# A change to a kernel

A Trainium2 kernel in raw Bass. Each change is traced through the code before it is run; then its result is given, and at the end why.

## The inputs

From the reference program:

~~~python
D_MODEL = 1024
BATCH = 1
SEQ = 256
DEPTH = 2
DEC_BATCH = 8
DEC_SEQ = 4
PAST_LEN = 2048
PAGE_SIZE = 128
N_A_LAYERS = (DEPTH + 1) // 2
N_B_LAYERS = DEPTH // 2
N_VRES = max(N_B_LAYERS - 1, 0)
CHUNK = 128
A_WIDTH = 2 * D_MODEL
A_GROUPS = 8
A_GROUP_DIM = A_WIDTH // A_GROUPS
HEAD_DIM = 64
N_HEADS = D_MODEL // HEAD_DIM
LORA_W = 64
LORA_A = 64
LORA_V = 32
LORA_G = 160
D_FF = 2816
N_EXPERTS = 8
TOP_K = 2
RMS_EPS = 1e-6
LN_EPS = 1e-5
GN_EPS = 64e-5
kernel_name = "gmlp_chunk_rwkv7_hybrid_step"
~~~

The reference program's inputs, by name, type and shape:

~~~text
x_prompt: float32 [1, 256, 1024]
x_sample: float32 [8, 4, 1024]
state_shift: float32 [1, 8, 1024]
state_wkv: float32 [1, 8, 16, 64, 64]
norm_mix_g: float32 [2, 1024]
norm_ffn_g: float32 [2, 1024]
norm_out_g: float32 [1024]
a_w_in: float32 [1, 1024, 4096]
a_b_in: float32 [1, 4096]
a_ln_g: float32 [1, 2048]
a_ln_b: float32 [1, 2048]
a_w_s: float32 [1, 8, 128, 128]
a_b_s: float32 [1, 8, 128]
a_w_out: float32 [1, 2048, 1024]
b_mu: float32 [1, 6, 1024]
b_w_rkv: float32 [1, 3, 1024, 1024]
b_w0: float32 [1, 1024]
b_w1: float32 [1, 1024, 64]
b_w2: float32 [1, 64, 1024]
b_a0: float32 [1, 1024]
b_a1: float32 [1, 1024, 64]
b_a2: float32 [1, 64, 1024]
b_v0: float32 [0, 1024]
b_v1: float32 [0, 1024, 32]
b_v2: float32 [0, 32, 1024]
b_g1: float32 [1, 1024, 160]
b_g2: float32 [1, 160, 1024]
b_k_k: float32 [1, 1024]
b_k_a: float32 [1, 1024]
b_r_k: float32 [1, 16, 64]
b_lnx_g: float32 [1, 1024]
b_lnx_b: float32 [1, 1024]
b_w_out: float32 [1, 1024, 1024]
f_w_gate: float32 [1, 1024, 2816]
f_w_up: float32 [1, 1024, 2816]
f_w_down: float32 [1, 2816, 1024]
m_router: float32 [1, 1024, 8]
m_w_gate: float32 [1, 8, 1024, 2816]
m_w_up: float32 [1, 8, 1024, 2816]
m_w_down: float32 [1, 8, 2816, 1024]
~~~

## The kernel

This version passes the check below. Parts that the changes do not touch are left out, as marked.

~~~python
from contextlib import ExitStack
import concourse.bass as bass
from concourse import mybir
ALU = mybir.AluOpType
ACT = mybir.ActivationFunctionType
AX_X = mybir.AxisListType.X
F32 = mybir.dt.float32
F32R = mybir.dt.float32r
I32 = mybir.dt.int32
U32 = mybir.dt.uint32
P = 128
D, DC = 1024, 8
NP_, NB, NS = 256, 8, 4
SMP = NB * NS
T = NP_ + SMP
TILES = ((0, 128), (128, 128), (256, 32))
# ... lines 17 to 20 left out
LW, LG = 64, 160
E_, CAP = 8, 96
# ... lines 23 to 26 left out
SLOT = 2048
RING = 4
MRING = 8
ARENA = 49328
FRING = 3
HRING = 3
EPIECES = 33
ALL = E_ * EPIECES
def trunk_kernel(nc, a, out):
    with ExitStack() as ctx:
# ... lines 37 to 40 left out
        banks = [ctx.enter_context(nc.psum_tensor(f"bank{i}", [P, 512], F32)) for i in range(8)]
        xT = sb("xT", [P, DC, T])
        vec = sb("vec", [P, 256])
        vecrows = sb("vecrows", [P, 2, P])
        omka = sb("omka", [P, DC])
        ident = sb("ident", [P, P])
        ones = sb("ones", [P, P])
        halves = sb("halves", [P, P])
        eps = sb("eps", [P, 3])
        rt = sb("rt", [P, T])
        rinv = sb("rinv", [P, T])
        with nc.sbuf_tensor("arena", [P, ARENA], F32) as arena:
# ... lines 53 to 84 left out
        with ExitStack() as third:
            third.enter_context(nc.sbuf_tensor("skip_f", [P, 19712], F32))
            vP = third.enter_context(nc.sbuf_tensor("vP", [P, AC, T], F32))
        ering = sb("ering", [P, MRING, SLOT])
        wH = sb("wH", [P, HRING, SLOT], F32R)
        wL = sb("wL", [P, HRING, SLOT], F32R)
        with nc.sbuf_tensor("hrow", [P, 4, D], F32) as hrow:
            hrow = hrow[:, 1:4, :]
        hH, hL = [sb(name, [P, FC, CAP], F32R) for name in ("hH", "hL")]
        with nc.sbuf_tensor("ytk", [P, 3, 2, D], F32) as ytk:
            pass
        rows2 = sb("xrow", [P, 2, D])
        xrow = rows2[0:CAP]
        xgH, xgL = [sb(name, [P, DC, 2 * CAP], F32R) for name in ("xgH", "xgL")]
        ytk_rest = sb("ytk_rest", [P, 4 * D - 4 * DC * CAP])
        emem = sb("emem", [P, 1024])
        xtk = sb("xtk", [P, 3, D])
        yS = sb("yS", [P, D])
# ... lines 103 to 105 left out
        Sx = sb("Sx", [P, 3, 2 * CAP])
        Dh = nc.dram_tensor("token_rows", (T, D), F32, kind="Internal").ap()
# ... lines 108 to 111 left out
        def tokens(off, chunks=DC):
            return view(off, chunks * T, "p (c t) -> p c t", c=chunks)
        def slot(i, pattern, parts=P, n=SLOT, off=0, **kw):
            return view(i * SLOT + off, n, pattern, parts=parts, **kw)
        B = [RING * SLOT + DC * T * k for k in range(10)]
        TOK = B[9] + DC * T
        CHN = TOK + 9 * D
# ... lines 119 to 121 left out
        col, at = {}, 0
# ... lines 123 to 126 left out
        def vcol(name, c):
            return vec[:, col[name] + c:col[name] + c + 1]
# ... lines 129 to 150 left out
        kT, vfT, aT, dT = tokens(B[6]), tokens(B[7]), tokens(B[8]), tokens(B[9])
# ... lines 152 to 166 left out
        XT = view(B[0], 2 * D, "p (i h t) -> p i h t", i=2, h=H)
        X = view(B[0] + 2048, D, "p (h t) -> p h t", h=H)
# ... lines 169 to 176 left out
        lw1 = view(CHN + 3072, T, parts=LW)
        la1 = view(CHN + 3072 + T, T)[LW:P]
# ... lines 179 to 185 left out
        router = view(CHN + 7560, 64, "p (k e) -> p k e", k=DC)
# ... lines 187 to 193 left out
        W1q = view(CHN + 4096, 512, parts=2 * SMP)
        Qs = view(CHN + 4608, 256, "p (q r t) -> p q r t", q=4, r=2)
# ... lines 196 to 202 stand in the diff
        slots_i = eview(128, CAP)
        exp_i = eview(224, E_)
# ... lines 205 to 208 left out
        logit, top, topi, topf = rt3(0), rt3(1), rt3(2, U32), rt3(3)
        oh1, gate, chosen, place, wts = rt3(4), rt3(5), rt3(6), rt3(7), rt3(8)
        most = eview(rbase + 300, 2)
        most_i = eview(rbase + 302, 1).bitcast(I32)
        tokid = eview(rbase + 304, 3)
        pk = eview(rbase + 308, 6, "p (i k) -> p i k", i=3)
        pk1, pk2, pk3 = [eview(rbase + 316 + 8 * k, 6, "p (i k) -> p i k", i=3) for k in range(3)]
        ci = eview(rbase + 340, 6, "p (i k) -> p i k", i=3).bitcast(I32)
        ixi = eview(rbase + 348, E_).bitcast(I32)
# ... lines 218 to 223 stand in the diff
        LAST = E_ - 1
        psel = eview(rbase + 368, 48, "p (i k e) -> p i k e", i=3, k=2)
        S = {}
        for name in """const pool_order vec_in x_in wsS_in vec_ready tr_ready xt_ready sq_ready
# ... lines 228 to 230 left out
            lo1_ready lo1_done lo2_ready lo2_done kvr_ready kvr_done kk_raw kk_sq kn_ready kn_root kk_chain
# ... lines 232 to 238 stand in the diff
            S[name] = sem(name)
        landed = [sem(f"landed{i}") for i in range(MRING)]
# ... lines 241 to 283 left out
        for n, (loads, _, _) in enumerate(pieces):
            sums[n % RING] += 16 * len(loads)
            arrival.append(sums[n % RING])
        dense = sums + [16, 16, 16, 0]
# ... lines 288 to 292 left out
        def norm_pe(k, sq):
            nc.tensor.wait_ge(S["sq_sum"], (DC - 2) * k)
            nc.tensor.matmul(banks[6][:, 0:T], ones[:, :], sq[:, 0, :], start=True, stop=False)
            nc.tensor.wait_ge(S["sq_ready"], DC * k)
            nc.tensor.matmul(banks[6][:, 0:T], ones[:, :], sq[:, DC - 1, :], start=False, stop=True) \
                .then_inc(S["norm_sum"], 1)
# ... lines 299 to 303 left out
                nc.gpsimd.tensor_tensor(sq[:, 0, :], sq[:, 0, :], sq[:, c, :], ALU.add).then_inc(S["sq_sum"], 1)
        def norm_square(k, sq, c):
            nc.scalar.wait_ge(S["xt_ready"], DC * k + c + 1)
            nc.scalar.activation(sq[:, c, :], xT[:, c, :], ACT.Square).then_inc(S["sq_ready"], 1)
# ... lines 308 to 311 left out
        def norm_act(k, sq):
            for c in range(DC):
                norm_square(k, sq, c)
            nc.scalar.wait_ge(S["norm_sum"], k)
            nc.scalar.activation(rt[:, :], banks[6][:, 0:T], ACT.Ln, bias=eps[:, 0:1],
                                 scale=1.0 / D).then_inc(S["rms_ready"], 1)
            nc.scalar.wait_ge(S["rms_ready"], k)
            nc.scalar.activation(rinv[:, :], rt[:, :], ACT.Exp, scale=-0.5).then_inc(S["rinv_ready"], 1)
        def norm_dve(k, gain, dst):
            nc.vector.wait_ge(S["rinv_ready"], k)
            for c in range(DC):
                nc.vector.scalar_tensor_tensor(
                    out=dst[:, c, :], in0=xT[:, c, :], scalar=vec[:, gain + c:gain + c + 1],
                    in1=rinv[:, :], op0=ALU.mult, op1=ALU.mult).then_inc(S["h_ready"], 1)
# ... lines 326 to 380 left out
        def q_wait(eng, what, k):
            name, value = q_at[what, k]
# ... lines 383 to 404 stand in the diff
        TRANSPOSE_AT = (5, 9, 13, 17, 20, 22)
        BON = (6, 7, 0, 1, 2, 3, 6, 7)
# ... lines 407 to 412 stand in the diff
            return slice(64 * h2, 64 * h2 + 64)
        def bc(ap, axis, shape):
            return ap.unsqueeze(axis).to_broadcast(shape)
# ... lines 416 to 429 left out
        def _(sp):
# ... lines 431 to 461 left out
            for st in steps:
# ... lines 463 to 468 left out
                if st[0] == "q_st":
                    p = st[1]
                    q_wait(sp, "q_so", p)
                    sp.dma_start(out["wkv_sample"][0, :, 2 * p:2 * p + 2].rearrange("b h i j -> (h i) b j"), nat[p]) \
                        .then_inc(S["q_out"], 16)
# ... lines 474 to 480 stand in the diff
                sp.wait_ge(S["e_ya"], rd * E_ + (e + 1))
                sp.wait_ge(S["e_yd"], rd * E_ + (e + 1))
                sp.dma_start(Dy[CAP * e:CAP * e + CAP, :], yS[0:CAP, :]).then_inc(S["e_yout"], 16)
            def e_round(rd):
# ... lines 485 to 497 stand in the diff
                sp.dma_start(dst, ytk[0:n, i, 0, :]).then_inc(S["y_out"], 16)
# ... lines 499 to 518 left out
        def _(pool):
            g = nc.gpsimd
            count = [0]
            def step(ins):
                count[0] += 1
                ins.then_inc(S["pool_order"], 1)
                pool.wait_ge(S["pool_order"], count[0])
# ... lines 526 to 634 left out
            for i in range(3):
                g.iota(tokid[:, i:i + 1], pattern=[[0, 1]], base=P * i, channel_multiplier=1,
# ... lines 637 to 642 stand in the diff
            pool.dma_start(outg[:, :], a["norm_out_g"].rearrange("(o n) -> o n", o=1).to_broadcast([P, D])) \
                .then_inc(S["edge_rows"], 16)
# ... lines 645 to 656 stand in the diff
                                         in_offset=bass.IndirectOffsetOnAxis(ap=ixi[0:CAP, e:e + 1], axis=0)) \
                        .then_inc(S["e_rows"], 16)
# ... lines 659 to 683 left out
        def _(act):
# ... lines 685 to 795 left out
            s_.activation(lw1, banks[0][0:LW, 0:T], ACT.Tanh).then_inc(S["lo1_done"], 1)
            s_.activation(la1, banks[0][LW:P, 0:T], ACT.Copy).then_inc(S["lo1_done"], 1)
# ... lines 798 to 812 stand in the diff
# ... lines 813 to 831 left out
            for st in steps:
# ... lines 833 to 908 left out
                elif k == "gx":
                    act.wait_ge(S["gn_root"], DC)
                    for c in range(DC):
# ... lines 912 to 932 stand in the diff
                    s_.activation(xgH[:, 4 * j:4 * j + 4, CAP * (e % 2):CAP * (e % 2) + CAP],
                                  banks[2 + j][:, 0:4 * CAP].rearrange("p (c s) -> p c s", c=4),
                                  ACT.Copy).then_inc(S["e_xga"], 1)
            def e_result(rd, e):
                act.wait_ge(S["e_piece"], rd * ALL + (e + 1) * EPIECES)
# ... lines 938 to 953 stand in the diff
# ... lines 954 to 1023 left out
        def _(dve):
# ... lines 1025 to 1043 left out
            v.tensor_copy(vec[:, 0:P], banks[7][:, 0:P]).then_inc(S["vec_ready"], 1)
# ... lines 1045 to 1073 left out
                v.tensor_copy(xT[:, c, :], banks[4 + c % 2][:, 0:T]).then_inc(S["xt_ready"], 1)
# ... lines 1075 to 1088 left out
                    v.tensor_copy(vec[:, P:VEC_N], banks[7][:, 0:VEC_N - P]).then_inc(S["vec_ready"], 1)
# ... lines 1090 to 1136 left out
                v.scalar_tensor_tensor(out=fxL[:, c, :], in0=xT[:, c, :], scalar=vcol("norm_ffn_g", c),
                                       in1=fxH[:, c, :].bitcast(F32), op0=ALU.mult, op1=ALU.subtract).then_inc(S["f_xl"], 1)
# ... lines 1139 to 1144 left out
                v.tensor_tensor(xT[:, c, :], banks[c % 4][:, 0:T], xT[:, c, :], ALU.add).then_inc(S["xt_ready"], 1)
# ... lines 1146 to 1152 left out
                v.tensor_tensor(xT[:, c, :], sgF[:, c % 4, :], xT[:, c, :], ALU.add).then_inc(S["xt_ready"], 1)
# ... lines 1154 to 1268 left out
            for st in steps:
# ... lines 1270 to 1345 left out
                elif k == "gate":
                    c = st[1]
                    if c + 2 < DC:
                        gn_scale(c + 2)
# ... lines 1350 to 1359 stand in the diff
                ins.then_inc(S["r_chain"], 1)
            def steps_done():
                dve.wait_ge(S["r_chain"], chain[0])
# ... lines 1363 to 1372 stand in the diff
            steps_done()
# ... lines 1374 to 1381 left out
            steps_done()
            for i, (_, n) in enumerate(TILES):
# ... lines 1384 to 1417 stand in the diff
                    o = CAP * (e % 2)
                    v.tensor_tensor(xgL[:, 4 * j:4 * j + 4, o:o + CAP],
                                    banks[2 + j][:, 0:4 * CAP].rearrange("p (c s) -> p c s", c=4),
                                    xgH[:, 4 * j:4 * j + 4, o:o + CAP].bitcast(F32), ALU.subtract).then_inc(S["e_xgd"], 1)
            def e_result(rd, e):
                dve.wait_ge(S["e_piece"], rd * ALL + (e + 1) * EPIECES)
                if not main(rd) or e:
                    dve.wait_ge(S["e_yout"], rd * 16 * E_ + 16 * e - (0 if main(rd) else 16))
                v.tensor_copy(yS[0:CAP, 512:1024], banks[5][0:CAP, :]).then_inc(S["e_yd"], 1)
            def c_index(rd):
                base = 0 if main(rd) else rd * 4 + 1
                trash = (LAST if main(rd) else E_) * CAP
                v.tensor_scalar(pk1, pk, 0.0, None, ALU.is_ge).then_inc(S["c_chain"], 1)
                dve.wait_ge(S["c_chain"], base + 1)
                v.scalar_tensor_tensor(out=pk2, in0=pk, scalar=float(CAP), in1=pk1, op0=ALU.is_lt, op1=ALU.mult) \
                    .then_inc(S["c_chain"], 1)
                v.scalar_tensor_tensor(out=pk3, in0=topf[:, :, 0:2], scalar=float(CAP), in1=pk, op0=ALU.mult,
                                       op1=ALU.add).then_inc(S["c_chain"], 1)
                dve.wait_ge(S["c_chain"], base + 3)
                if main(rd):
                    v.scalar_tensor_tensor(out=pk2, in0=topf[:, :, 0:2], scalar=float(LAST), in1=pk2, op0=ALU.is_lt,
                                           op1=ALU.mult).then_inc(S["c_chain"], 1)
                    dve.wait_ge(S["c_chain"], base + 4)
                v.scalar_tensor_tensor(out=pk1, in0=pk3, scalar=-float(trash), in1=pk2, op0=ALU.add, op1=ALU.mult) \
                    .then_inc(S["c_chain"], 1)
                dve.wait_ge(S["c_chain"], base + (5 if main(rd) else 4))
                v.tensor_scalar(ci, pk1, float(trash), None, ALU.add).then_inc(S["c_idx"], 1)
# ... lines 1445 to 1478 left out
            def combine(rd):
                for i, (_, n) in enumerate(TILES):
                    for k in range(2):
                        dve.wait_ge(S["c_in"], rd * 96 + 96)
                        if k:
# ... lines 1484 to 1513 stand in the diff
                        q = MULT_AT.index(i)
# ... lines 1515 to 1541 left out
                if not main(rd):
                    e_result(rd, E_ - 1)
# ... lines 1544 to 1550 stand in the diff
# ... lines 1551 to 1580 left out
        def _(pe):
# ... lines 1582 to 1742 left out
# ... lines 1743 to 1757 stand in the diff
# ... lines 1758 to 1778 left out
            for n in range(0, 24, 2):
                w = slot(arrived(), "p (k n) -> p k n", k=DC)
                for j in range(2):
                    if n >= 20:
# ... lines 1783 to 1797 stand in the diff
# ... lines 1798 to 1818 left out
            for st in steps:
# ... lines 1820 to 2106 left out
                elif k == "wo":
# ... lines 2108 to 2114 left out
                    for c in range(4):
                        mm = t.matmul(banks[4 + c][:, 0:T], wo[c // 2][:, k_, P * (c % 2):P * (c % 2) + P], yT[:, k_, :],
# ... lines 2117 to 2122 stand in the diff
                    c = 2 * q + j
                    for k in range(DC):
# ... lines 2125 to 2164 stand in the diff
                for i, (_, rows) in enumerate(TILES):
# ... lines 2166 to 2182 stand in the diff
                    if c % 4 == 3:
                        mm.then_inc(S["e_xtr"], 1)
            def product(dst, lhs, rhs, start, stop):
                for m, (l, r) in enumerate(((0, 0), (0, 1), (1, 0))):
                    mm = t.matmul(dst, lhs[l], rhs[r], start=(start and m == 0), stop=(stop and m == 2),
                                  skip_group_check=True)
                return mm
            def e_hidden(rd, e, q):
# ... lines 2191 to 2193 left out
                for j in range(4 if q < 5 else 2):
                    mm = t.transpose(banks[6 + q % 2][:, CAP * j:CAP * j + CAP], hS[:, q % 2, P * j:P * j + P],
                                     ident[0:CAP, 0:CAP])
                mm.then_inc(S["e_htr"], 1)
# ... lines 2198 to 2204 stand in the diff
            def last_combine(hf):
# ... lines 2206 to 2220 left out
                return down(g, 1, 1)
# ... lines 2222 to 2232 stand in the diff
                    if i in UP_AT and (not main(rd) or e or i > 2):
# ... lines 2234 to 2237 left out
                    pe.wait_ge(S["e_lo"], rd * ALL + (g + 1))
# ... lines 2239 to 2245 stand in the diff
                                         [x[:, k, :] for x in w2], kk == 0, kk == DC - 1)
# ... lines 2247 to 2268 left out
                        mm.then_inc(S["last_sx"], 1)
# ... lines 2270 to 2277 stand in the diff
                with pe.Fori(0, 2) as ps:
# ... lines 2279 to 2297 left out
~~~

## The check

Each version is built for the chip and then run in the instruction-level simulator with its race detector on. The run must end, and the outputs must be finite and agree with the reference within bounds. A version can fail by a data race, a semaphore race, a deadlock, NaN or inf, wrong values, a read of memory that it has not written, or a refusal by the build. The simulator fills memory that was never written with NaN and refuses most reads of bytes that still belong to an earlier tile.

## Change 1, to the kernel above

~~~diff
--- before.py
+++ after.py
@@ -196,7 +196,6 @@
         XTq, Xq, T1q = [view(B[0] + 4352 + 512 * k, 512, "p (h t) -> p h t", parts=2 * SMP, h=H) for k in range(3)]
         SB = slice(SMP, 2 * SMP)
         wkvo = view(CHN + 1024 + 4 * T, 512, "p (c j) -> p c j", c=DC)
-        h3T = tokens(B[8])
         def eview(off, n, pattern=None, parts=P, **kw):
             return view(off, n, pattern, parts=parts, mem=emem, **kw)
         tri = eview(0, P)
@@ -218,6 +217,8 @@
         ost = eview(rbase + 356, 9, "p (k i) -> p k i", k=3)
         w7 = eview(rbase + 476, 9, "p (k i) -> p k i", k=3)
         ost2 = eview(rbase + 486, 3)
+        lnT, rinvT, first_w = eview(760, 3), eview(764, 3), eview(768, 3)
+        gainB = rows2[:, 0, :]
         r_first = DC + 3 * 5 + 3 + 3 * 5
         SwT = view(CHN + 6848, T, parts=CAP)
         got = (rows2[:, 0, :], rows2[:, 1, :], ytk_rest)
@@ -232,7 +233,7 @@
             rk_ready rb_ready bon_ready scan_ready pc_ready tk_tr tk_act sc_ready ms_ready xt0_ready
             xt_tr x0_ready t1_ready t1_done x_ready x_done w1_ready w1_act w1_dve u_ready u_act u_dve s_ready s_scaled
             s_done y_part y_ready y_done st_out nat_in q_out gn_mean gn_yc gn_sq gn_var
-            gn_root gn_add g_ready yg_ready wo_ready r_const edge_rows r_logit r_chain r_exp r_e r_sel r_pos r_most xtk_dve
+            gn_root gn_add g_ready yg_ready wo_ready r_const edge_rows r_logit r_chain r_exp r_sel r_pos r_most x0_rows x0_high
             h_tr h_act h_dve e_sx e_ix e_it e_rows e_xtr e_xga e_xgd e_piece e_hi e_lo e_sg e_he e_htr e_hh e_hl e_ya e_yd
             e_yout hrow_out c_chain c_idx c_in c_add o_next o_std chunkv_out y_out q_pe q_act q_dve q_pool exp_ready scaled r_done rows_in
             vec2_in x_sq x_scaled last_sx""".split():
@@ -383,22 +384,26 @@
             eng.wait_ge(S[name], value)
         def x_count(i, m, f, x):
             return 18 * i + 4 * (m - 1) + (2 * f + x if m < 5 else f) + 1
+        def eslot(g):
+            return (g + RING) % MRING
+        def hslot(g):
+            return (g + 2) % HRING
         def expert_load(sp, rd, g):
             e, i = g // EPIECES, g % EPIECES
             if i < 20:
                 w = a["m_w_up" if i % 4 >= 2 else "m_w_gate"][0, e].rearrange("(k p) n -> p k n", p=P)
                 src = w[:, 4 * (i % 2):4 * (i % 2) + 4, 512 * (i // 4):512 * (i // 4) + 512]
-                dst = ering[:, g % MRING, :].rearrange("p (k n) -> p k n", k=4)
+                dst = ering[:, eslot(g), :].rearrange("p (k n) -> p k n", k=4)
             elif i < 22:
                 w = a["m_w_up" if i == 21 else "m_w_gate"][0, e].rearrange("(k p) n -> p k n", p=P)
                 src = w[:, :, 2560:FF]
-                dst = ering[:, g % MRING, :].rearrange("p (k n) -> p k n", k=DC)
+                dst = ering[:, eslot(g), :].rearrange("p (k n) -> p k n", k=DC)
             else:
                 src = a["m_w_down"][0].rearrange("e (r k p) n -> (e r) p k n", k=2, p=P)[e * 11 + (i - 22)]
-                dst = ering[:, g % MRING, :].rearrange("p (k n) -> p k n", k=2)
+                dst = ering[:, eslot(g), :].rearrange("p (k n) -> p k n", k=2)
             if not main(rd) or g >= MRING:
                 sp.wait_ge(S["e_lo"], rd * ALL + (g - MRING + 1))
-            sp.dma_start(dst, src).then_inc(landed[g % MRING], 16)
+            sp.dma_start(dst, src).then_inc(landed[eslot(g)], 16)
         SILU_AT = (2, 6, 10, 14, 18, 21)
         MULT_AT = (4, 8, 12, 16, 20, 22)
         HID_AT = (6, 10, 14, 18, 21, 23)
@@ -407,6 +412,7 @@
         GATE_AT = (0, 4, 8, 12, 16, 20)
         UP_AT = (2, 6, 10, 14, 18, 21)
         ADD_AT = (14, 17, 20, 23, 26, 29)
+        ROWS_AT = (5, 6, 7, 0, 1, 3)
         def main(rd):
             return isinstance(rd, int)
         def hrows(h2):
@@ -474,7 +480,6 @@
             sp.wait_ge(S["end_rows"], 3)
             sp.dma_start(out["wkv_prompt"][0, 0].rearrange("(c h) i j -> (h i) c j", h=2), wkvo).then_inc(S["st_out"], 16)
             stream(len(pieces) - 1, len(pieces))
-            sp.wait_ge(S["wo_ready"], DC)
             sp.wait_ge(S["yg_ready"], DC)
             sp.wait_ge(S["q_out"], 16 * DC)
             def y_store(rd, e):
@@ -485,13 +490,17 @@
                 for g in range(ALL):
                     if g > EPIECES and g % EPIECES == 12:
                         y_store(rd, g // EPIECES - 1)
+                    if main(rd) and g == RING:
+                        sp.wait_ge(S["wo_ready"], DC)
+                    if main(rd) and g == 18:
+                        rows_store()
                     expert_load(sp, rd, g)
                 if not main(rd):
                     y_store(rd, E_ - 1)
-            for i, (t0, n) in enumerate(TILES):
-                sp.wait_ge(S["h_act"], i + 1)
-                sp.wait_ge(S["h_dve"], i + 1)
-                sp.dma_start(Dh[t0:t0 + n, :], hrow[0:n, i, :]).then_inc(S["hrow_out"], 16)
+            def rows_store():
+                for i, (t0, n) in enumerate(TILES):
+                    sp.wait_ge(S["h_dve"], i + 1)
+                    sp.dma_start(Dh[t0:t0 + n, :], hrow[0:n, i, :]).then_inc(S["hrow_out"], 16)
             def store(i):
                 n = TILES[i][1]
                 dst = out["y_sample"].rearrange("b t d -> (b t) d") if i == 2 else out["y_prompt"][0, P * i:P * i + P, :]
@@ -637,6 +646,10 @@
                        allow_small_or_imprecise_dtypes=True).then_inc(S["r_const"], 1)
             g.memset(pk, 0.0).then_inc(S["r_const"], 1)
             g.memset(topf, 0.0).then_inc(S["r_const"], 1)
+            pool.wait_ge(S["rows_in"], 64)
+            pool.wait_ge(S["vec_ready"], 2)
+            gain3 = vec[:, col["norm_ffn_g"] + 8:col["norm_ffn_g"] + 16]
+            g.tensor_tensor(router, router, bc(gain3, 2, [P, DC, E_]), ALU.mult).then_inc(S["r_const"], 1)
             step(g.memset(yS[0:1, :], 0.0))
             for e in (LAST, E_):
                 pool.dma_start(Dy[CAP * e:CAP * e + 1, :], yS[0:1, :]).then_inc(S["edge_rows"], 16)
@@ -645,12 +658,14 @@
             for c in range(DC):
                 pool.wait_ge(S["r_chain"], c + 1)
                 g.tensor_tensor(yT[:, c, :], yT[:, c, :], bonT[:, c, :], ALU.add).then_inc(S["gn_add"], 1)
+            q_wait(pool, "q_so", DC - 1)
+            pool.dma_start(gainB, a["norm_ffn_g"][1:2, :].to_broadcast([P, D])).then_inc(S["edge_rows"], 16)
             norm_add(3, tokens(B[9]))
-            pool.wait_ge(S["edge_rows"], 48)
+            pool.wait_ge(S["edge_rows"], 64)
             pool.wait_ge(S["hrow_out"], 48)
             def e_round(rd):
-                for e in range(E_):
-                    pool.wait_ge(S["e_it"], rd * E_ + (e + 1))
+                for e in range(0 if rd else 1, E_):
+                    pool.wait_ge(S["e_it"], rd * E_ + e)
                     if rd or e >= 2:
                         pool.wait_ge(S["e_xtr"], rd * 2 * E_ + 2 * (e - 1))
                     g.indirect_dma_start(out=xrow[:, e % 2, :], out_offset=None, in_=Dh[:, :],
@@ -798,15 +813,18 @@
             act.wait_ge(S["lo1_ready"], 2)
             s_.activation(lg1[:, 0, :], banks[2][:, 0:T], ACT.Sigmoid).then_inc(S["lo1_done"], 1)
             s_.activation(lg1[0:LG - P, 1, :], banks[3][0:LG - P, 0:T], ACT.Sigmoid).then_inc(S["lo1_done"], 1)
-            for n in range(16):
+            def decay_rate(n):
                 act.wait_ge(S["lo2_ready"], n + 1)
-                dst, name = (dT, "b_w0") if n < 8 else (aT, "b_a0")
-                s_.activation(dst[:, n % 8, :], banks[4 + n % 4][:, 0:T], ACT.Sigmoid, bias=vcol(name, n % 8)) \
+                dst, name = (aT, "b_a0") if n % 2 else (dT, "b_w0")
+                s_.activation(dst[:, n // 2, :], banks[4 + n % 4][:, 0:T], ACT.Sigmoid, bias=vcol(name, n // 2)) \
                     .then_inc(S["lo2_done"], 1)
             for n in range(16):
                 act.wait_ge(S["kvr_ready"], n + 1)
                 dst = (kT[:, n % 8, :], vfT[:, n % 8, :])[n // 8]
                 s_.activation(dst, banks[n % 4][:, 0:T], ACT.Copy).then_inc(S["kvr_done"], 1)
+                if n < 4:
+                    for m in range(4 * n, 4 * n + 4):
+                        decay_rate(m)
                 if n == 8:
                     for c in range(DC):
                         act.wait_ge(S["kk_raw"], c + 1)
@@ -912,21 +930,11 @@
                         s_.activation(rstd[:, c, :], rstd[:, c, :], ACT.Exp, scale=-0.5).then_inc(S["gn_root"], 1)
             act.wait_ge(S["q_out"], 16 * DC)
             act.wait_ge(S["st_out"], 16)
-            norm_act(3, tokens(B[9]))
-            for n in range(0, 6, 2):
-                act.wait_ge(S["h_tr"], n + 1)
-                i, q = n // 2, n % 2
-                rows = TILES[i][1]
-                s_.activation(hrow[0:rows, i, 512 * q:512 * q + 512], banks[2 + n % 4][0:rows, :], ACT.Copy) \
-                    .then_inc(S["h_act"], 1)
-            act.wait_ge(S["r_e"], 3)
-            for i, (_, n) in enumerate(TILES):
-                s_.activation(wts[0:n, i, 1:2], wts[0:n, i, 0:1], ACT.Exp).then_inc(S["r_exp"], 1)
             def e_w_high(rd, g):
-                act.wait_ge(landed[g % MRING], dense[g % MRING] + rd * (16 * ALL // MRING) + 16 * (g // MRING + 1))
+                act.wait_ge(landed[eslot(g)], dense[eslot(g)] + rd * (16 * ALL // MRING) + 16 * (g // MRING + 1))
                 if not (main(rd) and g < HRING):
                     act.wait_ge(S["e_piece"], rd * ALL + (g - HRING + 1))
-                s_.activation(wH[:, g % HRING, :], ering[:, g % MRING, :], ACT.Copy).then_inc(S["e_hi"], 1)
+                s_.activation(wH[:, hslot(g), :], ering[:, eslot(g), :], ACT.Copy).then_inc(S["e_hi"], 1)
             def e_x_high(rd, e):
                 for j in range(2):
                     act.wait_ge(S["e_xtr"], rd * 2 * E_ + (2 * e + j + 1))
@@ -938,16 +946,44 @@
                 if not main(rd) or e:
                     act.wait_ge(S["e_yout"], rd * 16 * E_ + 16 * e - (0 if main(rd) else 16))
                 s_.activation(yS[0:CAP, 0:512], banks[4][0:CAP, :], ACT.Copy).then_inc(S["e_ya"], 1)
-            for n in range(0, 6, 2):
-                act.wait_ge(S["h_tr"], 6 + n + 1)
-                i, q = n // 2, n % 2
+            sq3 = tokens(B[9])
+            for c in range(4):
+                norm_square(3, sq3, c)
+            e_w_high(0, 0)
+            norm_square(3, sq3, 4)
+            e_w_high(0, 1)
+            for c in range(5, DC):
+                norm_square(3, sq3, c)
+            act.wait_ge(S["norm_sum"], 3)
+            for rows, lo, hi in ((P, 0, 2), (SMP, 2, 3)):
+                s_.activation(lnT[0:rows, lo:hi], banks[4][0:rows, 24 + lo:24 + hi], ACT.Ln, bias=eps[0:rows, 0:1],
+                              scale=1.0 / D).then_inc(S["rms_ready"], 1)
+            act.wait_ge(S["rms_ready"], 4)
+            for rows, lo, hi in ((P, 0, 2), (SMP, 2, 3)):
+                s_.activation(rinvT[0:rows, lo:hi], lnT[0:rows, lo:hi], ACT.Exp, scale=-0.5).then_inc(S["rinv_ready"], 1)
+            for n in range(6):
+                act.wait_ge(S["h_tr"], n + 1)
+                i, q = n % 3, n // 3
                 rows = TILES[i][1]
-                s_.activation(xtk[0:rows, i, 512 * q:512 * q + 512], banks[4 + n % 4][0:rows, :], ACT.Copy) \
+                s_.activation(xtk[0:rows, i, 512 * q:512 * q + 512], banks[ROWS_AT[n]][0:rows, :], ACT.Copy) \
                     .then_inc(S["h_act"], 1)
+            act.wait_ge(S["r_sel"], 6)
+            act.wait_ge(S["rinv_ready"], 4)
+            for i, (_, n) in enumerate(TILES):
+                s_.activation(wts[0:n, i, 1:2], wts[0:n, i, 0:1], ACT.Exp, scale=rinvT[0:n, i:i + 1]).then_inc(S["r_exp"], 1)
+            s_.preload_act_table_set("silu_and_others")
+            for c in range(DC):
+                if c % 4 == 3:
+                    act.wait_ge(S["e_xtr"], c // 4 + 1)
+                else:
+                    act.wait_ge(S["x0_rows"], c - c // 4 + 1)
+                s_.activation(xgH[:, c, 0:CAP], banks[2 + c // 4][:, CAP * (c % 4):CAP * (c % 4) + CAP], ACT.Copy,
+                              scale=vcol("norm_ffn_g", DC + c)).then_inc(S["e_xga" if c % 4 == 3 else "x0_high"], 1)
             def e_round(rd):
-                e_w_high(rd, 0)
-                e_w_high(rd, 1)
-                e_x_high(rd, 0)
+                if not main(rd):
+                    e_w_high(rd, 0)
+                    e_w_high(rd, 1)
+                    e_x_high(rd, 0)
                 for g in range(ALL):
                     e, i = g // EPIECES, g % EPIECES
                     if i == 0 and e:
@@ -1350,10 +1386,15 @@
                     dve.wait_ge(S["gn_add"], DC + c + 1)
                     dve.wait_ge(S["g_ready"], c + 1)
                     v.tensor_tensor(yT[:, c, :], banks[c % 4][:, 0:T], yT[:, c, :], ALU.mult).then_inc(S["yg_ready"], 1)
+            def e_w_low(rd, g):
+                dve.wait_ge(S["e_hi"], rd * ALL + (g + 1))
+                v.tensor_tensor(wL[:, hslot(g), :], ering[:, eslot(g), :], wH[:, hslot(g), :].bitcast(F32),
+                                ALU.subtract).then_inc(S["e_lo"], 1)
             for c in range(DC):
+                if c == 6:
+                    e_w_low(0, 0)
                 dve.wait_ge(S["wo_ready"], c + 1)
                 v.tensor_tensor(xT[:, c, :], banks[(c + 4) % 8][:, 0:T], xT[:, c, :], ALU.add).then_inc(S["xt_ready"], 1)
-            norm_dve(3, col["norm_ffn_g"] + 8, tokens(B[8]))
             chain = [DC]
             def step(ins):
                 chain[0] += 1
@@ -1363,10 +1404,10 @@
             def link(ins):
                 step(ins)
                 steps_done()
-            dve.wait_ge(S["r_const"], 9)
+            dve.wait_ge(S["r_const"], 10)
             dve.wait_ge(S["r_logit"], 1)
             for i, (_, n) in enumerate(TILES):
-                step(v.tensor_copy(logit[0:n, i, 0:8], banks[(0, 7, 1)[i]][0:n, 8 * i:8 * i + 8]))
+                step(v.tensor_copy(logit[0:n, i, 0:8], banks[4][0:n, 8 * i:8 * i + 8]))
             steps_done()
             for i, (_, n) in enumerate(TILES):
                 step(v.max(out=top[0:n, i, 0:8], in_=logit[0:n, i, 0:8]))
@@ -1384,34 +1425,34 @@
                 v.scalar_tensor_tensor(out=chosen[0:n, i, 0:8], in0=exp_i[0:n, :], scalar=topf[0:n, i, 1:2],
                                        in1=oh1[0:n, i, 0:8], op0=ALU.is_equal, op1=ALU.add).then_inc(S["r_sel"], 1)
             for i, (_, n) in enumerate(TILES):
-                v.tensor_tensor(wts[0:n, i, 0:1], top[0:n, i, 1:2], top[0:n, i, 0:1], ALU.subtract).then_inc(S["r_e"], 1)
-            for n in range(1, 6, 2):
-                dve.wait_ge(S["h_tr"], n + 1)
-                i, q = n // 2, n % 2
-                rows = TILES[i][1]
-                v.tensor_copy(hrow[0:rows, i, 512 * q:512 * q + 512], banks[2 + n % 4][0:rows, :]).then_inc(S["h_dve"], 1)
+                v.tensor_tensor(wts[0:n, i, 0:1], top[0:n, i, 1:2], top[0:n, i, 0:1], ALU.subtract).then_inc(S["r_sel"], 1)
+            dve.wait_ge(S["rinv_ready"], 4)
+            dve.wait_ge(S["r_sel"], 3)
+            for i, (_, n) in enumerate(TILES):
+                v.tensor_tensor(first_w[0:n, i:i + 1], chosen[0:n, i, 0:1], rinvT[0:n, i:i + 1], ALU.mult).then_inc(S["r_sel"], 1)
             dve.wait_ge(S["r_pos"], 1)
             for i, (_, n) in enumerate(TILES):
-                link(v.tensor_copy(place[0:n, i, 0:8], banks[1][0:n, 32 + 8 * i:40 + 8 * i]))
+                step(v.tensor_copy(place[0:n, i, 0:8], banks[4][0:n, 32 + 8 * i:40 + 8 * i]))
+            steps_done()
+            dve.wait_ge(S["r_sel"], 9)
+            for i, (_, n) in enumerate(TILES):
+                v.tensor_scalar(Sx[0:n, i, 0:CAP], slots_i[0:n, :], place[0:n, i, 0:1], first_w[0:n, i:i + 1],
+                                ALU.is_equal, ALU.mult).then_inc(S["e_sx"], 1)
             def e_slots(rd, e):
-                if not main(rd) or e >= 2:
-                    dve.wait_ge(S["e_ix"], rd * E_ + (e - 1))
+                if main(rd) and e == 2:
+                    dve.wait_ge(S["e_xtr"], 2)
+                elif not main(rd) or e > 2:
+                    dve.wait_ge(S["e_ix"], rd * E_ + (e - 2))
                 o = CAP * (e % 2)
                 for i, (_, n) in enumerate(TILES):
                     v.tensor_scalar(Sx[0:n, i, o:o + CAP], slots_i[0:n, :], place[0:n, i, e:e + 1],
                                     chosen[0:n, i, e:e + 1], ALU.is_equal, ALU.mult).then_inc(S["e_sx"], 1)
             def e_index(rd, e):
-                dve.wait_ge(S["e_ix"], rd * E_ + (e + 1))
+                dve.wait_ge(S["e_ix"], rd * E_ + e)
                 v.tensor_copy(ixi[0:CAP, e:e + 1], banks[3][0:CAP, 500:501]).then_inc(S["e_it"], 1)
-            e_slots(0, 0)
-            v.reduce_max(most[:, 0:1], banks[1][:, 64:72], AX_X).then_inc(S["r_most"], 1)
-            e_index(0, 0)
+            v.reduce_max(most[:, 0:1], banks[4][:, 64:72], AX_X).then_inc(S["r_most"], 1)
             dve.wait_ge(S["r_most"], 1)
             v.tensor_copy(most_i, most[:, 0:1]).then_inc(S["r_most"], 1)
-            def e_w_low(rd, g):
-                dve.wait_ge(S["e_hi"], rd * ALL + (g + 1))
-                v.tensor_tensor(wL[:, g % HRING, :], ering[:, g % MRING, :], wH[:, g % HRING, :].bitcast(F32),
-                                ALU.subtract).then_inc(S["e_lo"], 1)
             def e_x_low(rd, e):
                 for j in range(2):
                     dve.wait_ge(S["e_xga"], rd * 2 * E_ + (2 * e + j + 1))
@@ -1484,30 +1525,51 @@
                             dve.wait_ge(S["c_add"], rd * 6 + 6 + (2 * i + 1))
                         v.scalar_tensor_tensor(out=xtk[0:n, i, :], in0=ytk[0:n, i, k, :], scalar=wts[0:n, i, 3 + k:4 + k],
                                                in1=xtk[0:n, i, :], op0=ALU.mult, op1=ALU.add).then_inc(S["c_add"], 1)
-            for i, (_, n) in enumerate(TILES):
-                dve.wait_ge(S["r_exp"], 3)
-                link(v.tensor_scalar(wts[0:n, i, 2:3], wts[0:n, i, 1:2], 1.0, None, ALU.add))
-                link(v.reciprocal(wts[0:n, i, 3:4], wts[0:n, i, 2:3]))
-                link(v.tensor_tensor(wts[0:n, i, 4:5], wts[0:n, i, 1:2], wts[0:n, i, 3:4], ALU.mult))
-                for k in range(2):
-                    link(v.scalar_tensor_tensor(out=psel[0:n, i, k, :], in0=exp_i[0:n, :], scalar=topf[0:n, i, k:k + 1],
-                                                in1=place[0:n, i, 0:8], op0=ALU.is_equal, op1=ALU.mult,
-                                                accum_out=pk[0:n, i, k:k + 1]))
-            for n in range(1, 6, 2):
-                dve.wait_ge(S["h_tr"], 6 + n + 1)
-                i, q = n // 2, n % 2
-                rows = TILES[i][1]
-                v.tensor_copy(xtk[0:rows, i, 512 * q:512 * q + 512], banks[4 + n % 4][0:rows, :]).then_inc(S["xtk_dve"], 1)
+            def weights_chain():
+                for i, (_, n) in enumerate(TILES):
+                    dve.wait_ge(S["r_exp"], 3)
+                    link(v.tensor_scalar(wts[0:n, i, 2:3], wts[0:n, i, 1:2], 1.0, None, ALU.add))
+                    link(v.reciprocal(wts[0:n, i, 3:4], wts[0:n, i, 2:3]))
+                    link(v.tensor_tensor(wts[0:n, i, 4:5], wts[0:n, i, 1:2], wts[0:n, i, 3:4], ALU.mult))
+                    for k in range(2):
+                        link(v.scalar_tensor_tensor(out=psel[0:n, i, k, :], in0=exp_i[0:n, :], scalar=topf[0:n, i, k:k + 1],
+                                                    in1=place[0:n, i, 0:8], op0=ALU.is_equal, op1=ALU.mult,
+                                                    accum_out=pk[0:n, i, k:k + 1]))
+            def token_row(i):
+                n = TILES[i][1]
+                dve.wait_ge(S["h_act"], 6)
+                dve.wait_ge(S["edge_rows"], 64)
+                v.scalar_tensor_tensor(out=hrow[0:n, i, :], in0=xtk[0:n, i, :], scalar=rinvT[0:n, i:i + 1],
+                                       in1=gainB[0:n, :], op0=ALU.mult, op1=ALU.mult).then_inc(S["h_dve"], 1)
+            def x_low_first(j):
+                for c in range(4 * j, 4 * j + 4):
+                    if c % 4 == 3:
+                        dve.wait_ge(S["e_xga"], j + 1)
+                    else:
+                        dve.wait_ge(S["x0_high"], c - j + 1)
+                    mm = v.scalar_tensor_tensor(out=xgL[:, c, 0:CAP], in0=banks[2 + j][:, CAP * (c % 4):CAP * (c % 4) + CAP],
+                                                scalar=vcol("norm_ffn_g", DC + c), in1=xgH[:, c, 0:CAP].bitcast(F32),
+                                                op0=ALU.mult, op1=ALU.subtract)
+                mm.then_inc(S["e_xgd"], 1)
+            x_low_first(0)
+            e_w_low(0, 1)
+            x_low_first(1)
             def e_round(rd):
                 if not main(rd):
                     e_slots(rd, 0)
                     e_index(rd, 0)
-                e_w_low(rd, 0)
-                e_w_low(rd, 1)
-                e_x_low(rd, 0)
-                c_index(rd)
+                    e_w_low(rd, 0)
+                    e_w_low(rd, 1)
+                    e_x_low(rd, 0)
+                    c_index(rd)
                 for g in range(ALL):
                     e, i = g // EPIECES, g % EPIECES
+                    if main(rd) and g in (3, 5, 7):
+                        token_row((g - 3) // 2)
+                    if main(rd) and g == 10:
+                        weights_chain()
+                    if main(rd) and g == 12:
+                        c_index(rd)
                     if i == 0 and e:
                         e_result(rd, e - 1)
                     if i in MULT_AT:
@@ -1544,7 +1606,7 @@
                     combine(rd)
             e_round(0)
             assert chain[0] == r_first
-            dve.wait_ge(S["edge_rows"], 48)
+            dve.wait_ge(S["edge_rows"], 64)
             with dve.If(dve.value_load(most_i[0:1, 0:1], min_val=0, max_val=T) > CAP):
                 add_last(0)
                 add_last(1)
@@ -1743,15 +1805,14 @@
             s_ = arrived()
             w2v = (slot(s_, None, parts=LW, n=D), slot(s_, None, n=D, off=D)[LW:P])
             pe.wait_ge(S["end_rows"], 2)
-            for n in range(16):
-                if n % 8 == 0:
-                    pe.wait_ge(S["lo1_done"], n // 8 + 1)
-                if n >= 4:
-                    pe.wait_ge(S["lo2_done"], n - 3)
-                c = n % 8
-                t.matmul(banks[4 + n % 4][:, 0:T], w2v[n // 8][:, P * c:P * c + P], (lw1, la1)[n // 8],
-                         start=True, stop=True).then_inc(S["lo2_ready"], 1)
-            pe.wait_ge(S["lo1_done"], 4)
+            pe.wait_ge(S["lo1_done"], 2)
+            def decay_rate(c):
+                for half in range(2):
+                    n = 2 * c + half
+                    if n >= 4:
+                        pe.wait_ge(S["lo2_done"], n - 3)
+                    t.matmul(banks[4 + n % 4][:, 0:T], w2v[half][:, P * c:P * c + P], (lw1, la1)[half],
+                             start=True, stop=True).then_inc(S["lo2_ready"], 1)
             def bonus(c):
                 pe.wait_ge(S["rk_ready"], c + 1)
                 if 2 <= c < 6:
@@ -1783,15 +1844,20 @@
                         pe.wait_ge(S["r_done"], n + j - 19)
                     elif n >= 4:
                         pe.wait_ge(S["kvr_done"], n + j - 3)
+                    elif n == 2:
+                        pe.wait_ge(S["lo1_done"], 4)
                     m = n // 8
                     project(banks[(n + j) % 4][:, 0:T], lambda k: w[:, k, P * j:P * j + P], (m1T, m0T, m1T)[m], DC,
                             "kvr_ready", 8 + 8 * m)
+                    if n + j < 4:
+                        decay_rate(2 * (n + j))
+                        decay_rate(2 * (n + j) + 1)
                 if n == 10:
                     for c in range(DC):
                         pe.wait_ge(S["kk_sq"], c + 1)
-                        if c < 4:
-                            pe.wait_ge(S["lo2_done"], 13 + c)
-                        else:
+                        if c == 0:
+                            pe.wait_ge(S["lo2_done"], 16)
+                        elif c >= 4:
                             pe.wait_ge(S["kn_root"], c - 3)
                         t.matmul(banks[4 + c % 4][:, 0:T], halves[:, :], kkT[:, c, :], start=True, stop=True) \
                             .then_inc(S["kn_ready"], 1)
@@ -2117,6 +2183,19 @@
                                       start=(k_ == 0), stop=(k_ == DC - 1))
                         if k_ == DC - 1:
                             mm.then_inc(S["wo_ready"], 1)
+            def row_logits(c):
+                pe.wait_ge(S["xt_ready"], 3 * DC + c + 1)
+                for i, (t0, n) in enumerate(TILES):
+                    mm = t.matmul(banks[4][0:n, 8 * i:8 * i + 8], xT[:, c, t0:t0 + n], router[:, c, :],
+                                  start=(c == 0 and i == 0), stop=(c == DC - 1), skip_group_check=True)
+                return mm
+            def row_transposes(n):
+                i, q = n % 3, n // 3
+                t0, rows = TILES[i]
+                for j in range(4):
+                    mm = t.transpose(banks[ROWS_AT[n]][0:rows, P * j:P * j + P], xT[:, 4 * q + j, t0:t0 + rows], ident[:, :])
+                mm.then_inc(S["h_tr"], 1)
+            pe.wait_ge(S["r_const"], 10)
             for q in range(2, 4):
                 w = slot(arrived(), "p (k n) -> p k n", k=DC)
                 for j in range(2):
@@ -2125,40 +2204,36 @@
                         mm = t.matmul(banks[c - 4][:, 0:T], w[:, k, P * j:P * j + P], yT[:, k, :],
                                       start=(k == 0), stop=(k == DC - 1))
                     mm.then_inc(S["wo_ready"], 1)
-            pe.wait_ge(S["xt_ready"], 3 * DC + 4)
-            norm_pe(3, tokens(B[9]))
-            pe.wait_ge(S["rows_in"], 64)
-            for k in range(DC):
-                pe.wait_ge(S["h_ready"], 2 * DC + k + 1)
+                    if c < DC - 1:
+                        row_logits(2 * c - 8)
+                        row_logits(2 * c - 7)
+            row_transposes(0)
+            row_logits(DC - 2)
+            row_logits(DC - 1).then_inc(S["r_logit"], 1)
+            sq3 = tokens(B[9])
+            pe.wait_ge(S["sq_sum"], 3 * (DC - 2))
+            pe.wait_ge(S["sq_ready"], 3 * DC)
+            for c in (0, DC - 1):
                 for i, (t0, n) in enumerate(TILES):
-                    mm = t.matmul(banks[(0, 7, 1)[i]][0:n, 8 * i:8 * i + 8], h3T[:, k, t0:t0 + n], router[:, k, :],
-                                  start=(k == 0), stop=(k == DC - 1))
-            mm.then_inc(S["r_logit"], 1)
-            for n in range(6):
-                i, q = n // 2, n % 2
-                t0, rows = TILES[i]
-                if n >= 4:
-                    pe.wait_ge(S["h_act" if n % 2 == 0 else "h_dve"], 1)
-                for j in range(4):
-                    mm = t.transpose(banks[2 + n % 4][0:rows, P * j:P * j + P], h3T[:, 4 * q + j, t0:t0 + rows], ident[:, :])
-                mm.then_inc(S["h_tr"], 1)
+                    mm = t.matmul(banks[4][0:n, 24 + i:25 + i], sq3[:, c, t0:t0 + n], ones[:, 0:1],
+                                  start=False, stop=(c > 0), skip_group_check=True)
+            mm.then_inc(S["norm_sum"], 1)
+            for n in range(1, 6):
+                row_transposes(n)
             pe.wait_ge(S["r_sel"], 3)
-            pe.wait_ge(S["r_const"], 9)
             first = True
             for i, (_, n) in enumerate(TILES):
                 for j in range(i + 1):
                     nj = TILES[j][1]
                     lhs = tri[0:n, 0:n] if j == i else ones[0:nj, 0:n]
-                    t.matmul(banks[1][0:n, 32 + 8 * i:40 + 8 * i], lhs, chosen[0:nj, j, 0:8],
+                    t.matmul(banks[4][0:n, 32 + 8 * i:40 + 8 * i], lhs, chosen[0:nj, j, 0:8],
                              start=first, stop=(j == i), skip_group_check=True)
                     first = False
             for j in range(3):
                 nj = TILES[j][1]
-                mm = t.matmul(banks[1][:, 64:72], ones[0:nj, :], chosen[0:nj, j, 0:8], start=False, stop=(j == 2),
+                mm = t.matmul(banks[4][:, 64:72], ones[0:nj, :], chosen[0:nj, j, 0:8], start=False, stop=(j == 2),
                               skip_group_check=True)
             mm.then_inc(S["r_pos"], 1)
-            pe.wait_ge(S["h_act"], 3)
-            pe.wait_ge(S["h_dve"], 3)
             def e_index(rd, e):
                 pe.wait_ge(S["e_sx"], rd * 3 * E_ + 3 * (e + 1))
                 o = CAP * (e % 2)
@@ -2166,17 +2241,16 @@
                     mm = t.matmul(banks[3][0:CAP, 500:501], Sx[0:rows, i, o:o + CAP], tokid[0:rows, i:i + 1],
                                   start=(i == 0), stop=(i == 2))
                 mm.then_inc(S["e_ix"], 1)
-            e_index(0, 0)
-            for n in range(6):
-                i, q = n // 2, n % 2
-                t0, rows = TILES[i]
-                if n >= 4:
-                    pe.wait_ge(S["h_act"] if n % 2 == 0 else S["xtk_dve"], 4 if n % 2 == 0 else 1)
-                for j in range(4):
-                    mm = t.transpose(banks[4 + n % 4][0:rows, P * j:P * j + P], xT[:, 4 * q + j, t0:t0 + rows], ident[:, :])
-                mm.then_inc(S["h_tr"], 1)
+            pe.wait_ge(S["e_sx"], 3)
+            for c in range(DC):
+                if c % 4 == 0:
+                    pe.wait_ge(S["h_act"], 3 * (c // 4) + 3)
+                for i, (_, n) in enumerate(TILES):
+                    mm = t.matmul(banks[2 + c // 4][:, CAP * (c % 4):CAP * (c % 4) + CAP], xtk[0:n, i, P * c:P * c + P],
+                                  Sx[0:n, i, 0:CAP], start=(i == 0), stop=(i == 2))
+                mm.then_inc(S["e_xtr" if c % 4 == 3 else "x0_rows"], 1)
             def e_tokens(rd, e):
-                pe.wait_ge(S["e_rows"], rd * 16 * E_ + 16 * (e + 1))
+                pe.wait_ge(S["e_rows"], rd * 16 * E_ + 16 * e)
                 for c in range(DC):
                     mm = t.transpose(banks[2 + c // 4][:, CAP * (c % 4):CAP * (c % 4) + CAP],
                                      xrow[:, e % 2, P * c:P * c + P], ident[0:CAP, 0:CAP])
@@ -2198,7 +2272,7 @@
             def down(g, k, hf):
                 i = g % EPIECES
                 r = i - 22
-                w2 = [x[:, g % HRING, :].rearrange("p (k n) -> p k n", k=2) for x in (wH, wL)]
+                w2 = [x[:, hslot(g), :].rearrange("p (k n) -> p k n", k=2) for x in (wH, wL)]
                 return product(banks[4 + hf][0:CAP, :], [x[:, 2 * r + k, :] for x in (hH, hL)],
                                [x[:, k, 512 * hf:512 * hf + 512] for x in w2],
                                i == 22 and k == 0, i == 32 and k == 1)
@@ -2222,11 +2296,13 @@
             def e_round(rd):
                 if not main(rd):
                     e_index(rd, 0)
-                e_tokens(rd, 0)
+                    e_tokens(rd, 0)
                 for g in range(ALL):
                     e, i = g // EPIECES, g % EPIECES
                     o = CAP * (e % 2)
-                    if i == 0:
+                    if main(rd) and g < 2:
+                        pe.wait_ge(S["e_xgd"], g + 1)
+                    elif i == 0:
                         pe.wait_ge(S["e_xgd"], rd * 2 * E_ + 2 * (e + 1))
                     if i in GATE_AT and (not main(rd) or e or i):
                         pe.wait_ge(S["e_sg"], rd * 6 * E_ + (6 * e + GATE_AT.index(i)))
@@ -2239,7 +2315,7 @@
                     if i < 22:
                         kn, half = (4, i % 2) if i < 20 else (DC, 0)
                         b, w = ((i % 4) // 2, 512) if i < 20 else (i - 20, 256)
-                        w2 = [x[:, g % HRING, :].rearrange("p (k n) -> p k n", k=kn) for x in (wH, wL)]
+                        w2 = [x[:, hslot(g), :].rearrange("p (k n) -> p k n", k=kn) for x in (wH, wL)]
                         for k in range(kn):
                             kk = kn * half + k
                             mm = product(banks[b][0:CAP, 0:w], [x[:, kk, o:o + CAP] for x in (xgH, xgL)],
@@ -2270,8 +2346,6 @@
                 if main(rd):
                     pe.wait_ge(S["e_yd"], E_)
                     last_combine(1)
-            pe.wait_ge(S["h_act"], 6)
-            pe.wait_ge(S["xtk_dve"], 3)
             pe.wait_ge(S["r_most"], 2)
             e_round(0)
             with pe.If(pe.value_load(most_i[0:1, 0:1], min_val=0, max_val=T) > CAP):
~~~

### Trace

1. Hunks in order.
- `h3T` goes. `lnT, rinvT, first_w` are new in `emem` at 760, 764, 768; `gainB = rows2[:, 0, :]`.
- Semaphores: `r_e`, `xtk_dve` out; `x0_rows`, `x0_high` in.
- `eslot(g)=(g+4)%8`, `hslot(g)=(g+2)%3`, `ROWS_AT=(5,6,7,0,1,3)`.
- SP: `wo_ready` wait moves to `g == RING`; `rows_store()` moves to `g == 18`, inside expert round 0.
- Pool: router scaled by gain, `gainB` DMA, gathers start at expert 1.
- ACT and PE: decay-rate matmuls interleave with k/v (banks 4 to 7).
- ACT: squares, Ln/Exp per token, `xtk` copies, first `xgH` made directly.
- DVE: `e_w_low` moves up; logits, positions, counts read from bank 4; `token_row` at g=3,5,7 writes `hrow`; `weights_chain` at 10, `c_index` at 12.
- PE: `row_logits`, norm sums, positions all in bank 4; transposes of `xT`; `x0` selection matmuls in banks 2 and 3.

2. Ring slots. `eslot` gives g=0..3 slots 4..7 and g=4 slot 0; RING=4, MRING=8. `dense = sums + [16,16,16,0]` is indexed by `eslot(g)`, and so is `landed`. For g=0: 16+16 on `landed[4]`; for g=8 the same semaphore at 16+32. ALL=264 gives 33 loads per slot, so the round term 16*33 holds. `hslot` at g=0,1,2 is 2,0,1, reused at g+3, guarded by `e_piece >= g-2`. Since 264 is divisible by 8 and by 3, later rounds line up. The counts close.

3. Output projection and logits. DVE adds bank (c+4)%8 for chunk c; bank 4 is chunk 0. `row_logits(0)` waits `xt_ready >= 25`, which chunk 0's read of bank 4 increments, so the first write into bank 4 is ordered. In the loop c=4 runs logits 0 and 1, c=5 runs 2 and 3, c=6 runs 4 and 5; 6 and 7 follow. `start` is true only for c=0, i=0, on all 128 partitions, which clears the bank's bits; the Trainium skill's PSUM page says a later matmul without that flag overwrites where the bit is clear. Tiles at columns 8 and 16 therefore begin with an overwrite. Numerically this closes, and the norm columns 24 to 26 also start on clear bits.

4. Row transposes. n=0 goes to bank 5, whose chunk 1 was added before `xt_ready >= 26`, already passed. n=1..5 use banks 6, 7, 0, 1, 3, all read by chunk 7's add (`xt_ready >= 32`, waited by `row_logits(7)`). Chunk group 4q..4q+3 is final by then. `x0` in bank 2 waits `h_act >= 3` (q=0 halves) and bank 3 waits `h_act >= 6`, so the n=5 copy out of bank 3 is finished. Closed.

5. Scaling by weight and norm. Logits use raw `xT` and a gain-scaled router; ranking per token is unaffected by a positive factor. `Exp(scale=rinvT)` rescales the difference. `first_w = chosen * rinvT`, then `Sx` holds that factor at each slot and `xgH` multiplies the gain. That equals the old normalised row. `r_sel` counts 3 chosen, 3 differences, 3 `first_w`; waits are 3, 6, 9, met in DVE order. Closed.

6. Bank 4 between engines. PE issues `row_logits(DC - 1).then_inc(S["r_logit"], 1)`, then waits `sq_sum` and `sq_ready` and writes `banks[4][0:n, 24 + i:25 + i]`. DVE, after `r_logit`, reads `banks[4][0:n, 8 * i:8 * i + 8]`. Does anything order the two? PE's two waits come from Pool's and ACT's squares, which depend on `xt_ready`, not on the logit copies. Nothing does. Likewise ACT's Ln reads `banks[4][..., 24 + lo:24 + hi]` after `norm_sum`, while PE writes position columns 32 onward after only `r_sel >= 3`, which DVE reaches without ACT's Ln. The Trainium skill's PSUM page makes a TensorE write and another engine's access to the same bank and quadrant a collision even at disjoint columns. Both pairs are open. Earlier the logits lay in banks 0, 7 and 1, away from the norm's bank 6. The bytes are disjoint, so a detector that goes by bytes alone would stay silent on these.

7. Where `hrow` lies. Counting floats from the arena base: `ering` 0..16384, `wH` 16384..22528, `wL` 22528..28672. `hrow` is entered in a `with` that closes at once, and `hH`, `hL` are allocated next, from 28672. The same idiom fits `ytk`: 6144 floats equal `rows2` 2048, `xgH`+`xgL` 3072 and `ytk_rest` 1024. So `hrow[:, 1:4]` is 29696..32768. With FF=2816, FC=22, `hH` is 28672..30784 and `hL` 30784..32896. The old `1:4` skip fits too: `h3T` at B[8] ended at 28928.

8. Tile by tile: row tile 0 is 29696..30720, over `hH` chunks 10 to 21. Row tile 1 is 30720..31744, over `hH` chunk 21 and `hL` chunks 0 to 9. Row tile 2 is 31744..32768, over `hL` chunks 10 to 20. Formerly the rows were stored before the round: Pool waited `hrow_out >= 48` before any gather, PE's `e_tokens` waited `e_rows`, and every expert product followed, so `hH` and `hL` came later than the store.

9. Now: expert 0's input comes from `x0` matmuls and waits no gather. DVE runs `token_row((g - 3) // 2)` at g=3,5,7; tile 1 is written at g=5. SP's `rows_store()` stands before load 18, behind load 17, which waits `e_lo >= 10`; it then waits each `h_dve`. Who holds the first write of `hL` until the store has read? `HID_AT` is (6, 10, 14, 18, 21, 23) and `TRANSPOSE_AT` (5, 9, ...): the first hidden quarter, four chunks, fills `hL` 30784..31168, inside row tile 1. The exact hH/hL write statements are left out, but products at `i == 22` read chunks 0 and 1, so they must be written by then.

10. Can a wait in the chain carry the store? `hrow_out` is waited by Pool before its gathers; the gathers for e=1 feed `e_rows`, `e_xtr` and expert 1 only. `e_w_high(18)` waits the landing of its own load. So until load 18 has landed, the weight chain does not show that the store has read its rows. For the first quarter matters are tighter: at `HID_AT[0] = 6` DVE has not reached `token_row(2)` at g=7, while the store of tile 2 waits `h_dve >= 3`. Tile 1's store, though, needs SP past load 17, hence `e_lo >= 10`. No printed line makes the `hL` write wait for it; if the write falls at i=6 it would also destroy row values before they are stored. Open: a read of the rows by DMA against writes of the same bytes.

11. Remaining places. `gainB` sits in `rows2[:, 0]`; the expert 2 gather overwrites it after `hrow_out >= 48`, which follows the last `token_row`. `edge_rows` reaches 64 with the fourth DMA, and the waits are 64. `sq3` in B[9] (28928..31232) is under row tile 0; `token_row` follows `rinv_ready`, which follows the norm sums. `r_const` rises to 10 for the router product. Decay rates: n maps to chunk n//2, and bank n%4+4 is reused after `lo2_done >= n-3`; ACT serves four after each of k/v 0..3, PE likewise, so no cycle. These close.

12. Ranking. Counts, waits and arithmetic agree. The riskiest change is moving the `hrow` store into the round while `hrow` shares bytes with `hH`/`hL`; the old ordering through the gather is gone for expert 0. Bank 4 adds collisions met even earlier. Either way the forecast is a data race; wrong values would be its consequence. The doubt that remains is a wait in the lines left out.

Verdict before the run: it fails with a data race (chance of passing: 12 in 100).

### Result

The version failed with a data race.

~~~text
PsumBankConflict: PSUM bank conflict (core 0): DVE READ(bank4) and the earlier PE WRITE(bank4) both use PSUM bank 4, partitions 0-31, and nothing orders them: the earlier instruction is PE instruction #5511 and engine DVE is only synchronized with PE instructions through #5506.
Prior Instruction I-16497 :  PE Matmult out=[dt.float32@bank4_set+25:[[512, 128], [1, 1]]] in=[dt.float32@ones_set:[[128, 128], [1, 1]], dt.float32@arena_set+31072:[[49328, 128], [1, 128]]] start_tensor_calc=False stop_tensor_calc=True tile_size=(128, 128) tile_position=(0, 0) 
Current Instruction I-7362 : DVE TensorCopy wait:S[r_logit]>=1 out=[dt.float32@emem_set+256:[[1024, 128], [1, 8]]] in=[dt.float32@bank4_set:[[512, 128], [1, 8]]]  update:S[r_chain]++1
~~~

## Trying a fix

Step 6 found it: `r_logit` releases DVE's bank 4 copy at PE #5506, while norm write #5511 follows unwaited. Banks 2 and 3 repeat the overlap through `x0_rows` and `x0_high`. Steps 9 and 10's `hrow` storage likewise needs its store finished before hidden writes.

~~~diff
--- before.py
+++ after.py
@@ -493,5 +493,5 @@
                     if main(rd) and g == RING:
                         sp.wait_ge(S["wo_ready"], DC)
-                    if main(rd) and g == 18:
+                    if main(rd) and g == 10:
                         rows_store()
                     expert_load(sp, rd, g)
@@ -957,5 +957,5 @@
             act.wait_ge(S["norm_sum"], 3)
             for rows, lo, hi in ((P, 0, 2), (SMP, 2, 3)):
-                s_.activation(lnT[0:rows, lo:hi], banks[4][0:rows, 24 + lo:24 + hi], ACT.Ln, bias=eps[0:rows, 0:1],
+                s_.activation(lnT[0:rows, lo:hi], banks[2][0:rows, 24 + lo:24 + hi], ACT.Ln, bias=eps[0:rows, 0:1],
                               scale=1.0 / D).then_inc(S["rms_ready"], 1)
             act.wait_ge(S["rms_ready"], 4)
@@ -974,8 +974,5 @@
             s_.preload_act_table_set("silu_and_others")
             for c in range(DC):
-                if c % 4 == 3:
-                    act.wait_ge(S["e_xtr"], c // 4 + 1)
-                else:
-                    act.wait_ge(S["x0_rows"], c - c // 4 + 1)
+                act.wait_ge(S["e_xtr"], c // 4 + 1)
                 s_.activation(xgH[:, c, 0:CAP], banks[2 + c // 4][:, CAP * (c % 4):CAP * (c % 4) + CAP], ACT.Copy,
                               scale=vcol("norm_ffn_g", DC + c)).then_inc(S["e_xga" if c % 4 == 3 else "x0_high"], 1)
@@ -1544,8 +1541,5 @@
             def x_low_first(j):
                 for c in range(4 * j, 4 * j + 4):
-                    if c % 4 == 3:
-                        dve.wait_ge(S["e_xga"], j + 1)
-                    else:
-                        dve.wait_ge(S["x0_high"], c - j + 1)
+                    dve.wait_ge(S["e_xga"], j + 1)
                     mm = v.scalar_tensor_tensor(out=xgL[:, c, 0:CAP], in0=banks[2 + j][:, CAP * (c % 4):CAP * (c % 4) + CAP],
                                                 scalar=vcol("norm_ffn_g", DC + c), in1=xgH[:, c, 0:CAP].bitcast(F32),
@@ -1565,6 +1559,8 @@
                 for g in range(ALL):
                     e, i = g // EPIECES, g % EPIECES
-                    if main(rd) and g in (3, 5, 7):
-                        token_row((g - 3) // 2)
+                    if main(rd) and g in (1, 2, 3):
+                        token_row(g - 1)
+                    if main(rd) and g == 4:
+                        dve.wait_ge(S["hrow_out"], 48)
                     if main(rd) and g == 10:
                         weights_chain()
@@ -2216,6 +2212,6 @@
             for c in (0, DC - 1):
                 for i, (t0, n) in enumerate(TILES):
-                    mm = t.matmul(banks[4][0:n, 24 + i:25 + i], sq3[:, c, t0:t0 + n], ones[:, 0:1],
-                                  start=False, stop=(c > 0), skip_group_check=True)
+                    mm = t.matmul(banks[2][0:n, 24 + i:25 + i], sq3[:, c, t0:t0 + n], ones[:, 0:1],
+                                  start=(c == 0 and i == 0), stop=(c > 0), skip_group_check=True)
             mm.then_inc(S["norm_sum"], 1)
             for n in range(1, 6):
~~~

Bank 2 was freed by chunk 6's add before the norm sums, and the first `x0` write waits `h_act`, after Ln. Whole-bank waits order the `x0` readers. Rows are complete at g=3, and SP reaches its store needing only `e_lo >= 2`, so DVE's wait at g=4 should not deadlock. It precedes the first hidden product. Omitted hidden-stage lines and other early storage reuse remain the main risks. Chance of passing: 70 in 100.

The patched version passed the check.

The run confirms that the bank 4 conflict is cured; the patched version was not run on a chip. The bank 2 and 3 waits and the `hrow` reordering were not tested alone, and the latter rests on left-out hidden-stage lines. "needing only `e_lo >= 2`" is false: SP's store also needs `wo_ready` and `h_dve`. Given up are the chunk-by-chunk overlap in banks 2 and 3 and the later row store; `x0_rows` and `x0_high` now have no printed waiter.

## Why change 1 failed

The deciding rule is the Trainium skill's PSUM page: two engines in one bank and quadrant at once collide even at disjoint columns, and the hardware does not arbitrate. A chip would be harmed whenever the accesses overlap in time (not run). Before the change the logits waited on `h_ready`, hence on the finished norm, and lay in banks 0, 7 and 1, with the norm sum in bank 6.

The trace in hindsight. Step 6 decided it: it named the logit copies against the norm writes in bank 4, the reported pair. Its doubt about a checker that goes by bytes is settled: the message names bank 4 and partitions 0-31 for accesses whose bytes are disjoint.

Step 11 is false in "is under row tile 0": `sq3` ends at 31232, so it also covers 30720 to 31232 of row tile 1.

Steps 9 and 10 rest on left-out `hH`/`hL` writes. The overlap of `hrow` is likely a second fault, but no run showed it; the patched version keeps the shared bytes and makes DVE wait for the store at g=4.

The trace missed a further bank hazard, so step 4's "Closed" does not hold for the `x0` chunks in banks 2 and 3: PE writes the next chunk into bank 2 or 3 after `x0_rows` lets ACT read the previous one there. `x0_high` likewise lets DVE read beside ACT. No run reported either, and the patched version waits for the whole bank.

To carry over. When a change packs several small results into one PSUM bank, check that every two accesses by different engines to the same bank and 32-partition quadrant are ordered, reads against reads included, and not only a reader against the write of its own columns.
